# A change to a kernel

A Trainium2 kernel in raw Bass. Each change is traced through the code before it is run; then its result is given, and at the end why.

## The inputs

From the reference program:

~~~python
D_MODEL = 1024
BATCH = 1
SEQ = 256
DEPTH = 1
DEC_BATCH = 8
DEC_SEQ = 4
PAST_LEN = 2048
PAGE_SIZE = 128
D_MIX = D_MODEL
D_RET = D_MIX // 2
D_MOBA = D_MIX - D_RET
RET_HEADS = 4
RET_DK = D_RET // RET_HEADS
RET_DV = D_RET // RET_HEADS
RET_CHUNK = 128
MOBA_HEADS = 8
MOBA_HD = D_MOBA // MOBA_HEADS
MOBA_BLOCK = 256
MOBA_TOPK = 3
MOBA_Q_BLOCK = 64
N_EXPERTS = 32
TOP_K = 4
D_FF = D_MODEL
SWIGLU_LIMIT = 7.0
SWIGLU_ALPHA = 1.702
ROPE_BASE = 10000.0
EPS = 1e-5
D_IN = 4 * D_RET + 3 * D_MOBA
SPLIT_POINTS = (D_RET, 2 * D_RET, 3 * D_RET, 4 * D_RET, 4 * D_RET + D_MOBA, 4 * D_RET + 2 * D_MOBA)
NEG = -1e30
kernel_name = 'hymba_retention_moba_moe_step'
_drawn_inputs = setup_inputs
def setup_inputs(seed: int = 0) -> dict:
    key = jax.random.key(seed)
    ks = jax.random.split(key, 18)
    f32 = jnp.float32
    n_pages = PAST_LEN // PAGE_SIZE
    n_used = DEC_BATCH * n_pages
    n_phys = n_used + n_used // 4
    def nrm(k, shape, s):
        return jax.random.normal(k, shape, f32) * s
    return {
        'x_prompt': nrm(ks[0], (BATCH, SEQ, D_MODEL), 1.0),
        'x_sample': nrm(ks[1], (DEC_BATCH, DEC_SEQ, D_MODEL), 1.0),
        'cache_k': nrm(ks[2], (DEPTH, n_phys, PAGE_SIZE, MOBA_HEADS, MOBA_HD), 1.0),
        'cache_v': nrm(ks[3], (DEPTH, n_phys, PAGE_SIZE, MOBA_HEADS, MOBA_HD), 1.0),
        'state_ret': nrm(ks[4], (DEPTH, DEC_BATCH, RET_HEADS, RET_DK, RET_DV), 0.3),
        'page_table': jax.random.permutation(ks[5], n_phys)[:n_used].reshape(DEC_BATCH, n_pages).astype(jnp.int32),
        'norm1_g': 1.0 + nrm(ks[6], (DEPTH, D_MODEL), 0.02),
        'w_in': nrm(ks[7], (DEPTH, D_MODEL, D_IN), D_MODEL ** -0.5),
        'ret_norm_g': 1.0 + nrm(ks[8], (DEPTH, D_RET), 0.02),
        'w_out': nrm(ks[9], (DEPTH, D_MIX, D_MODEL), D_MIX ** -0.5),
        'norm2_g': 1.0 + nrm(ks[10], (DEPTH, D_MODEL), 0.02),
        'router_w': nrm(ks[11], (DEPTH, D_MODEL, N_EXPERTS), D_MODEL ** -0.5),
        'router_b': nrm(ks[12], (DEPTH, N_EXPERTS), 0.01),
        'w_gate_up': nrm(ks[13], (DEPTH, N_EXPERTS, D_MODEL, 2 * D_FF), D_MODEL ** -0.5),
        'b_gate_up': nrm(ks[14], (DEPTH, N_EXPERTS, 2 * D_FF), 0.01),
        'w_down': nrm(ks[15], (DEPTH, N_EXPERTS, D_FF, D_MODEL), D_FF ** -0.5),
        'b_down': nrm(ks[16], (DEPTH, N_EXPERTS, D_MODEL), 0.01),
        'final_norm_g': 1.0 + nrm(ks[17], (D_MODEL,), 0.02),
    }
def setup_inputs(seed=0):
    import zlib
    import numpy as np
    out = dict(_drawn_inputs(seed))
    spreads = {}
    factors = {'b_gate_up': 8.0, 'b_down': 8.0, 'final_norm_g': 2.853}
    for name, (base, spread) in spreads.items():
        noise = np.random.default_rng([zlib.crc32(name.encode()), seed]).standard_normal(out[name].shape)
        drawn = base * np.exp(spread * noise) if base else spread * noise
        out[name] = __import__('jax').numpy.asarray(drawn.astype(out[name].dtype))
    for name, factor in factors.items():
        out[name] = (out[name] * factor).astype(out[name].dtype)
    return out
~~~

## The kernel

This version passes the check below. Parts that the changes do not touch are left out, as marked.

~~~python
from contextlib import ExitStack
import numpy as np
import concourse.bass as bass
from concourse import mybir
F32 = mybir.dt.float32
I32 = mybir.dt.int32
U32 = mybir.dt.uint32
ALU = mybir.AluOpType
ACT = mybir.ActivationFunctionType
AXX = mybir.AxisListType.X
P = 128
D = 1024
KC = D // P
LP = 256
NS = 32
SEQS = 8
PAGES = 16
TILES = 3
TOK = LP + NS
# ... lines 20 to 98 left out
    table, at = {"late": (first_late, 0)}, 0
# ... lines 100 to 106 left out
    def bank(self):
        return self.banks[self.n % 2]
# ... lines 109 to 126 left out
def build_kernel(nc, t, table, outs):
    with ExitStack() as ctx:
        def sem(name):
            return ctx.enter_context(nc.semaphore(name))
# ... lines 131 to 133 left out
        arena = ctx.enter_context(nc.sbuf_tensor("arena", [P, WORDS], F32))
        psum = ctx.enter_context(nc.psum_tensor("psum", [P, 8, 512], F32))
        def at(start, *dims):
            flat = arena[:, start:start + int(np.prod(dims))]
            if len(dims) == 1:
                return flat
            names = "abcd"[:len(dims)]
            return flat.rearrange(f"p ({' '.join(names)}) -> p {' '.join(names)}",
                                  **dict(zip(names, dims)))
# ... lines 143 to 146 left out
        DN = 16384
# ... lines 148 to 153 left out
        z_rg = at(DN + 3072, TILES, 512)
        turn_2 = at(DN + 4608, TILES, RH, 64)
        z_rv = at(DN + 5376, TILES, 512)
# ... lines 157 to 165 left out
        gain = at(cur, 28); cur += 28
        gain_in = at(cur, P); cur += P
        stat = at(cur, 64); cur += 64
# ... lines 169 to 178 left out
        HT = cur; cur += 2304
        h_t = at(HT, KC, TOK)
        Z = cur; cur += 4608
# ... lines 182 to 186 left out
        mv_s = at(cur, 512); cur += 512
        SR = cur; cur += 4096
        s_raw = at(SR, 2, PAGES * P)
        Q = cur; cur += 3328
        mq_t = at(Q, 4, TOK)
        mk_t = at(Q + 1152, 4, TOK)
        qk = at(Q + 2304, 2, 16, NS)
        MX = cur; cur += 2304
        mix_t = at(MX, KC, TOK)
        gain2_in = at(SR + 256, 256)
        q_own = at(MX + D, 2, 4, NS)
        k_rows = at(MX + D + 256, 2 * PAGES).bitcast(U32)
        v_rows_new = at(MX + D + 288, SEQS, PAGES // 2).bitcast(U32)
        turn_1 = at(MX, TILES, RH, 64)
        q_t32 = at(SR, P)
        o_sb = (at(SR + 1024, 512), mv_s)
        PT = cur; cur += 1024
        pt_sb = at(PT, 2, 512)
        pt_own = at(DN + 7936, 2, P)
        out_s0, out_s1 = mv_s, pt_sb[:, 0, :]
# ... lines 207 to 211 left out
        qdm = at(HT, RH, SEQS, 36)
# ... lines 213 to 219 stand in the diff
        hn = at(Z, TILES, D)
        out2 = at(Z + 3072, D)
        y_quarters = at(Z + 4096, 256)
        gain_quarters = at(SR + 2048, 256)
        same_row = at(SR + 2304, P)
        xt = at(HT, KC, P)
# ... lines 226 to 229 left out
        at_sb = mv_s.rearrange("p (q t) -> p q t", q=4)
# ... lines 231 to 254 left out
        before = at(Q + 1114, 2, 64)
# ... lines 256 to 272 left out
        x_p = t["x_prompt"][0].rearrange("(t p) d -> p t d", p=P)
        x_s = t["x_sample"].rearrange("s i d -> (s i) d")
        w_in = t["w_in"][0].rearrange("(k p) e -> p k e", p=P)
        w_out = t["w_out"][0].rearrange("(k p) e -> p k e", p=P)
# ... lines 277 to 283 left out
        late_in, st2_stored = sem("late_in"), sem("st2_stored")
        consts_in, tables_in, gains_in, pages_in, router_in = map(sem, (
            "consts_in", "tables_in", "gains_in", "pages_in", "router_in"))
        x_in = [sem(f"x_in{i}") for i in range(TILES)]
        win_in = [sem(f"win_in{i}") for i in range(3)]
        v_in = [sem(f"v_in{i}") for i in range(3)]
        k_in = [sem(f"k_in{i}") for i in range(4)]
        v_rows_ready = sem("v_rows_ready")
# ... lines 292 to 303 stand in the diff
        p_bias, p_exp, p_probs = map(sem, ("p_bias", "p_exp", "p_probs"))
        mvs_ready, mk_stored, mv_stored = map(sem, ("mvs_ready", "mk_stored", "mv_stored"))
        rot_done, kdec_ready, qdec_ready, vblk_ready = map(sem, (
            "rot_done", "kdec_ready", "qdec_ready", "vblk_ready"))
        state_new, state_stored, st2_ready = map(sem, ("state_new", "state_stored", "st2_ready"))
        sig_ready, var_ready, std_ready, ret_ready = map(sem, (
            "sig_ready", "var_ready", "std_ready", "ret_ready"))
        wo_full, y_zero, y_ready, y_std, y_rstd, hn_ready = map(sem, (
            "wo_full", "y_zero", "y_ready", "y_std", "y_rstd", "hn_ready"))
        lg_full, d4_ready, e4_ready, gates_ready, rank_full = map(sem, (
            "lg_full", "d4_ready", "e4_ready", "gates_ready", "rank_full"))
        gt_full, rank_ready, moe_zero = map(sem, ("gt_full", "rank_ready", "moe_zero"))
        over_ready, work_ready = sem("over_ready"), sem("work_ready")
        wt_in = [sem(f"wt_in{i}") for i in range(RING)]
        w_used, u_read, esel_ready, hn_copied, quarters_ready = map(sem, (
            "w_used", "u_read", "esel_ready", "hn_copied", "quarters_ready"))
        glu_ready, sigm_ready, a_ready, at_full, at_ready, out_ready = map(sem, (
            "glu_ready", "sigm_ready", "a_ready", "at_full", "at_ready", "out_ready"))
        comb_full, comb_added, sgt_full, sgt_ready = map(sem, (
            "comb_full", "comb_added", "sgt_full", "sgt_ready"))
        lin_ready, selg_eq, qdm_zero = sem("lin_ready"), sem("selg_eq"), sem("qdm_zero")
        sel_ready, selg_ready, xt_full, xt_ready = map(sem, (
            "sel_ready", "selg_ready", "xt_full", "xt_ready"))
        picked_ready = sem("picked_ready")
        sq_ready, f_rstd, yo_ready, stored = map(sem, ("sq_ready", "f_rstd", "yo_ready", "stored"))
        y_placed, out_half, half_in, final_full, sq_quarters = map(sem, (
            "y_placed", "out_half", "half_in", "final_full", "sq_quarters"))
        mark = {}
# ... lines 332 to 343 left out
        def _(pe):
            A = Ring((0, 1), a_full, a_empty)
            V = Ring((2, 3), d_full, d_empty)
            mm, tr = nc.tensor.matmul, nc.tensor.transpose
            def transposes(ring, blocks, rows=P):
                ring.wait_empty(pe)
                b = ring.bank()
                col = 0
                for src in blocks:
                    m = src.shape[1]
                    last = tr(psum[0:m, b, col:col + rows], src, ident[0:rows, 0:rows])
                    col += rows
                return ring.filled(last)
# ... lines 357 to 360 left out
            def stay_awake(bank, times):
                for _ in range(times):
                    mm(psum[:, bank, :].rearrange("p (a b) -> p a b", a=4), ident,
                       ident.unsqueeze(1).broadcast_to([P, 4, P]), start=True, stop=True)
# ... lines 365 to 380 left out
            pe.wait_ge(a_empty, n_x)
            pe.wait_ge(d_empty, V.n)
            def sample_part(b):
                pe.wait_ge(win_in[b % 3], 16 * (b // 3 + 1))
                w = win[:, b % 3]
                A.wait_empty(pe)
                for k in range(KC):
                    for j in range(4):
                        last = mm(psum[NS * j:NS * (j + 1), A.bank(), 0:P],
                                  h_t[:, k, LP:TOK], w[:, k, j * P:(j + 1) * P],
                                  start=k == 0, stop=k == KC - 1)
                return A.filled(last)
            def k_unit(u):
# ... lines 394 to 401 left out
                for x in range(4):
                    for c in range(4):
                        last = mm(psum[NS * c:NS * (c + 1), bank, P * (n % 4):P * (n % 4 + 1)],
# ... lines 405 to 422 stand in the diff
            def slot_transposes(slot):
# ... lines 424 to 426 left out
            stay_awake(5, 2)
            mark["q_sample"] = (a_full, sample_part(0), q_bank)
            prompt_part(0, 0)
# ... lines 430 to 445 stand in the diff
                for c in range(4):
# ... lines 447 to 465 stand in the diff
                n = transposes(A, [s_raw[:, g, 512 * q + 256 * x + r:512 * q + 256 * (x + 1):2]
                                   for x in range(2) for r in range(2)])
                mark[f"pt{v}"] = (a_full, n)
                return n
            def own_transposes(g):
                pe.wait_ge(own_probs, g + 1)
                V.wait_empty(pe)
                tr(psum[0:NS, V.bank(), 0:P], own_s[:, g, :], ident)
                pe.wait_ge(o_recip, g + 1)
                for s in range(4):
                    last = mm(psum[NS * s:NS * (s + 1), V.bank(), P:P + 1], ident[:, s::4], sm[:, g, 50:51],
                              start=True, stop=True)
                return V.filled(last)
            def values(v, n_pt, n_own=None):
                g, q = v // 4, v % 4
                pe.wait_ge(a_empty, n_pt)
                if q == 0:
# ... lines 483 to 488 stand in the diff
                for x in range(2):
                    n = 2 * v + x
                    pe.wait_ge(v_in[n % 3], 64 * (n // 3 + 1))
                    for r in range(2):
                        for s in range(4):
                            j = 2 * x + r
                            last = mm(psum[NS * s:NS * (s + 1), 6 + g, :],
                                      pt_sb[:, v % 2, j * P + s:(j + 1) * P:4],
                                      v_raw(n)[:, s, 512 * r:512 * (r + 1)], start=False,
                                      stop=q == 3 and j == 3, skip_group_check=True)
                    last.then_inc(v_used, 1)
            def o_transposes(g):
                pe.wait_ge(o_norm, g + 1)
# ... lines 502 to 511 stand in the diff
                V.wait_empty(pe)
                heads = HEADS0[4 * u:4 * u + 4] if u < 2 else HEADS1[2 * (u - 2):2 * (u - 2) + 2]
                for n, h in enumerate(heads):
                    r = 64 * (h % 2)
                    tile, w = (0, P) if u < 2 else (1, LP)
                    last = mm(psum[:, V.bank(), n * w:(n + 1) * w],
                              mq_t[r:r + 64, h // 2, tile * P:(tile + 1) * P],
                              mk_t[r:r + 64, h // 2, 0:w], start=True, stop=True)
                V.filled(last)
            values(0, pt, po)
# ... lines 522 to 531 stand in the diff
            for u in range(6):
                n = transposes(V if u % 2 else A, [s_prompt[:, 4 * u + j, :] for j in range(4)])
# ... lines 534 to 540 stand in the diff
                for c in range(2):
                    for u in range(2):
                        h = 2 * (2 * half + c) + u
                        o = psum[64 * u:64 * (u + 1), b, c * LP:(c + 1) * LP]
                        n0, n1 = HEADS0.index(h), 8 + 2 * HEADS1.index(h)
                        mm(o[:, 0:P], z[:, 2, 0, 64 * h:64 * (h + 1)], pt_prompt[:, n0, :],
                           start=True, stop=True)
                        mm(o[:, P:LP], z[:, 2, 0, 64 * h:64 * (h + 1)], pt_prompt[:, n1, :],
                           start=True, stop=False)
                        last = mm(o[:, P:LP], z[:, 2, 1, 64 * h:64 * (h + 1)],
# ... lines 551 to 564 left out
            pt = p_transposes(3)
            values(3, pt)
            evacuated(rt)
            sc = []
            for tile in range(3):
                w = COLS[tile]
                lo = tile * P
                V.wait_empty(pe)
                for h in range(RH):
# ... lines 574 to 581 stand in the diff
                    last = mm(psum[:, ring.bank(), h * P:(h + 1) * P], k_dec[:, tile, h, :],
                              z_rv[:, tile, h * P:(h + 1) * P], start=True, stop=True)
                n = ring.filled(last)
                if tile == 0:
# ... lines 586 to 596 stand in the diff
                              win[:, (7 + half) % 3, k, :], start=k == 4, stop=k == 3,
                              skip_group_check=True)
                return last
            def output_sample(half):
                A.wait_empty(pe)
                for k in range(KC):
                    for j in range(4):
                        last = mm(psum[NS * j:NS * (j + 1), A.bank(), 0:P], mix_t[:, k, LP:TOK],
                                  win[:, (7 + half) % 3, k, j * P:(j + 1) * P],
                                  start=k == 0, stop=k == KC - 1)
                mark[f"w_out_s{half}"] = (a_empty, A.filled(last))
# ... lines 608 to 617 left out
            def sample_retention_output():
                A.wait_empty(pe)
                o = [psum[NS * h:NS * (h + 1), A.bank(), 0:P] for h in range(RH)]
                for h in range(RH):
                    mm(o[h], sc_s[0:NS, h, :], z_rv[0:NS, 2, h * P:(h + 1) * P],
                       start=True, stop=False, skip_group_check=True)
                for s in range(SEQS):
                    for h in range(RH):
                        last = mm(o[h], qdm_flat[:, h, NS * s:NS * (s + 1)], state[:, s, h, :],
                                  start=False, stop=s == SEQS - 1, skip_group_check=True)
                A.filled(last)
# ... lines 629 to 634 stand in the diff
                    V.wait_empty(pe)
                    last = mm(psum[:, V.bank(), :], k_dec[0:NS, 2, h, :],
                              v_blk[0:NS, 4 * half:4 * half + 4, :], start=True, stop=True)
                    V.filled(last)
                mark[f"vblk{h}"] = (V.full, V.n)
            attention, retention = range(4, 8), range(4)
# ... lines 641 to 644 left out
            pt = p_transposes(6)
# ... lines 646 to 648 left out
            pe.wait_ge(a_empty, n_st1)
# ... lines 650 to 658 left out
            pt = p_transposes(7)
# ... lines 660 to 667 left out
            def logits(tile):
                w = COLS[tile]
                for k in range(KC):
                    last = mm(psum[0:w, LOGITS[tile], E * tile:E * (tile + 1)], h2_t[:, k, tile * P:tile * P + w],
                              rw[:, k, :], start=k == 0, stop=k == KC - 1)
                return last
            def norm_transposes(tile):
                for ring, k0 in ((A, 0), (V, 4)):
                    transposes(ring, [hn[:, tile, k * P:(k + 1) * P] for k in range(k0, k0 + 4)])
            evacuated(ret_mix[:1])
            output_part(0, 0, 4, retention).then_inc(wo_full, 1)
            output_part(0, 1, 6, retention).then_inc(wo_full, 1)
            pe.wait_ge(a_empty, A.n)
            pe.wait_ge(d_empty, V.n)
            output_sample(0)
# ... lines 683 to 703 stand in the diff
            pe.wait_ge(late_in, 16)
            def count(tile, lhs, src, **flags):
                return mm(psum[:, 5, E * tile:E * (tile + 1)], lhs, picked[:, src, :],
                          skip_group_check=True, **flags)
            pe.wait_ge(picked_ready, 2)
            count(0, earlier, 0, start=True, stop=True)
# ... lines 710 to 716 stand in the diff
            def gather(n, kk):
                pe.wait_ge(sel_ready, n + 1)
                for m in range(2):
                    for bank in range(2):
                        cols = slice(512 * bank + 256 * kk + m, 512 * bank + 256 * (kk + 1), 2)
                        o = psum[:, 6 + bank, P * (2 * kk + m):P * (2 * kk + m + 1)]
                        for tile in range(2):
                            mm(o, hn[:, tile, cols], sel[:, tile].rearrange("p a b -> p (a b)"),
# ... lines 725 to 902 left out
            pe.wait_ge(bias_in, 48)
# ... lines 904 to 930 left out
        def _(act):
# ... lines 932 to 937 left out
            def copy(out, in_, scale=1.0):
                return nc.scalar.activation(out, in_, ACT.Copy, scale=scale)
            def evacuate(out, rows=P, width=512):
                A.wait_full(act)
                A.emptied(copy(out, psum[0:rows, A.bank(), 0:width]))
            def evacuate_sample(out):
                A.wait_full(act)
# ... lines 945 to 950 stand in the diff
                    ins = copy(dst[:, k, tile * P:tile * P + w],
                               psum[:, A.bank(), n * w:(n + 1) * w], scale=gains[:, k:k + 1])
                A.emptied(ins)
            def evacuate_t(dst, tile):
                w = COLS[tile]
                A.wait_full(act)
                A.emptied(copy(dst[:, 0:4, tile * P:tile * P + w],
# ... lines 958 to 971 left out
            copy(x_sb[0:NS, 2, :], x_sb[0:NS, 2, :], scale=stat[0:NS, 8:9]).then_inc(x_scaled, 1)
            act.wait_ge(d_empty, 1)
# ... lines 974 to 1003 left out
            evacuate_sample(z[0:NS, 0, 2, :])
# ... lines 1005 to 1007 left out
            evacuate_block(z[:, 1])
# ... lines 1009 to 1015 stand in the diff
            act.wait_ge(a_empty, A.n)
            act.wait_ge(qk_zero, 2)
            for u in range(2):
                for g in range(2):
                    dst = q_own[64 * u:64 * (u + 1), g, :, 16 * u:16 * (u + 1)]
                    src = mq_t[64 * u:64 * (u + 1), :, LP + 16 * g:LP + 16 * (g + 1)]
                    ins = copy(dst.rearrange("p c (i s) -> p c s i", i=4), src.rearrange("p c (s i) -> p c s i", s=4))
            ins.then_inc(q_own_ready, 1)
            evacuate_block(z[:, 2])
            evacuate_t(mk_t, 0)
            evacuate_t(mk_t, 1)
# ... lines 1027 to 1050 stand in the diff
                ins = nc.scalar.activation(s_prompt[:, b, :], s_prompt[:, b, :], ACT.Exp,
                                           bias=pm[:, 16 + b:17 + b], scale=SCALE,
# ... lines 1053 to 1056 left out
                                           accum_out=pm[:, 40 + h:41 + h])
            ins.then_inc(p_exp, 1)
# ... lines 1059 to 1065 stand in the diff
                evacuate(pt_prompt[:, 4 * u:4 * u + 4, :].rearrange("p b t -> p (b t)"))
            A.wait_full(act)
            A.emptied(copy(mix_t[:, 4:6, 0:LP], psum[:, A.bank(), :].rearrange("p (c w) -> p c w", c=2)))
# ... lines 1069 to 1082 left out
            wait_all(act, mark["z6"])
# ... lines 1084 to 1091 left out
            def root(n, tile):
                act.wait_ge(y_ready, n + 1)
                link(nc.scalar.activation(hn[:, tile, :], y[:, tile, :], ACT.Square,
                                          accum_out=stat[:, 9 + tile:10 + tile]))
                nc.scalar.activation(stat[:, 12 + tile:13 + tile], stat[:, 9 + tile:10 + tile], ACT.Sqrt,
                                     scale=1.0 / D, bias=const("eps")).then_inc(y_std, 1)
            def scaled(n, tile):
                act.wait_ge(y_rstd, n + 1)
                copy(hn[:, tile, :], y[:, tile, :], scale=stat[:, 15 + tile:16 + tile])\
                    .then_inc(hn_ready, 1)
            root(0, 0)
            evacuate_sample(out_s0[0:NS, :])
            evacuate_sample(out_s1[0:NS, :])
            scaled(0, 0)
# ... lines 1106 to 1115 stand in the diff
            act.wait_ge(d4_ready, 1)
            nc.scalar.activation(top_w, top_w, ACT.Exp).then_inc(e4_ready, 1)
            def gathered(n):
                act.wait_ge(xt_full, n + 1)
                for k in range(KC):
                    ins = copy(xt[:, k, :], psum[:, 6 + k // 4, P * (k % 4):P * (k % 4 + 1)],
                               scale=gain[:, 20 + 4 * (k % 2) + k // 2:21 + 4 * (k % 2) + k // 2])
                ins.then_inc(xt_ready, 1)
            def pair(n, ahead):
                for e in range(2):
# ... lines 1126 to 1128 left out
                    copy(at_sb.rearrange("p q t -> p (q t)"), psum[:, 5, :]).then_inc(at_ready, 1)
                    if e == 0:
                        act.wait_ge(sgt_full, n + 2)
                        copy(sgt, psum[:, 7, 0:TILES * P]).then_inc(sgt_ready, 1)
# ... lines 1133 to 1139 left out
            def last_pair(n):
                for e in range(2):
# ... lines 1142 to 1144 left out
                    copy((at_last if e else at_sb).rearrange("p q t -> p (q t)"), psum[:, 5, :]).then_inc(at_ready, 1)
                    if e == 0:
                        act.wait_ge(sgt_full, n + 2)
                        copy(sgt, psum[:, 0, 0:TILES * P]).then_inc(sgt_ready, 1)
# ... lines 1149 to 1151 left out
                copy(out2[0:64, 512:1024], psum[64:128, 2, :]).then_inc(out_ready, 1)
                act.wait_ge(w_used, n * 12 + 12)
                copy(out2[64:128, 0:512], psum[0:64, 1, :]).then_inc(out_ready, 1)
# ... lines 1155 to 1169 left out
            nc.scalar.activation(squares[:, 0:256], psum[:, 0, 0:256], ACT.Square,
                                 accum_out=stat[:, 52:53]).then_inc(sq_quarters, 1)
# ... lines 1172 to 1179 left out
        def _(dve):
# ... lines 1181 to 1190 left out
            def evacuate_sample(out):
                V.wait_full(dve)
                for j in range(4):
                    ins = v.tensor_copy(out[:, P * j:P * (j + 1)], psum[NS * j:NS * (j + 1), V.bank(), 0:P])
                V.emptied(ins)
            def evacuate_scaled(dst, w, tile, chunks, gains):
                V.wait_full(dve)
                for n, k in enumerate(chunks):
                    ins = v.tensor_scalar(dst[:, k, tile * P:tile * P + w],
                                          psum[:, V.bank(), n * w:(n + 1) * w],
                                          gains[:, k:k + 1], None, ALU.mult)
                V.emptied(ins)
# ... lines 1203 to 1216 left out
            v.reciprocal(stat[:, 8:9], stat[:, 5:6]).then_inc(x_rstd, 1)
            dve.wait_ge(d_empty, 1)
# ... lines 1219 to 1221 left out
            v.reciprocal(stat[:, 6:8], stat[:, 3:5]).then_inc(x_rstd, 1)
# ... lines 1223 to 1273 left out
            def normalise(g):
                dve.wait_ge(v_used, 8 * (g + 1))
                v.tensor_scalar(o_sb[g], psum[:, 6 + g, :], sm[:, g, 51:52], None, ALU.mult).then_inc(o_norm, 1)
# ... lines 1277 to 1290 left out
            def evacuate_own(g):
                w = sm[:, g, :]
                V.wait_full(dve)
                v.tensor_copy(w[:, 51:52], psum[:, V.bank(), P:P + 1])
                V.emptied(v.tensor_copy(pt_own[0:NS, g, :], psum[0:NS, V.bank(), 0:P]))
# ... lines 1296 to 1334 left out
            dve.wait_ge(d_empty, n)
            v.reduce_max(pm[:, 0:8], s_prompt[:, 0:8, :], axis=AXX)
            link(v.reduce_max(pm[:, 8:16], s_prompt[:, 8:24, :].rearrange("p (h b) t -> p h (b t)", h=8), axis=AXX))
            v.tensor_scalar(pm[:, 16:32], pm[:, 0:16], -SCALE, None, ALU.mult).then_inc(p_bias, 1)
# ... lines 1339 to 1341 left out
            v.tensor_tensor(q_dec, rot_q[:, 1:3], qd[:, 1:3].unsqueeze(3).broadcast_to([P, 2, RH, P]),
                            ALU.mult).then_inc(qdec_ready, 1)
# ... lines 1344 to 1361 left out
            v.tensor_tensor(k_dec, rot_k, kd.unsqueeze(3).broadcast_to([P, TILES, RH, P]),
                            ALU.mult).then_inc(kdec_ready, 1)
# ... lines 1364 to 1368 left out
            V.emptied(v.tensor_copy(
                qdm[:, :, :, 0:4],
                psum[:, V.bank(), 0:P].rearrange("p (h s i) -> p h s i", h=RH, s=SEQS)))
            for tile in range(2):
                V.wait_full(dve)
                V.emptied(v.tensor_tensor(sc_p[:, tile].rearrange("p h t -> p (h t)"), psum[:, V.bank(), :],
                                          const("decay"), ALU.mult))
# ... lines 1376 to 1381 stand in the diff
                ins = v.scalar_tensor_tensor(st2[:, h, :], st1[:, h, :], GAMMA[h] ** P,
# ... lines 1383 to 1389 stand in the diff
                for half in range(2):
                    V.wait_full(dve)
                    s = state[:, 4 * half:4 * half + 4, h, :]
                    V.emptied(v.scalar_tensor_tensor(
                        s, s, GAMMA[h] ** 4, psum[:, V.bank(), :].rearrange("p (s d) -> p s d", s=4),
                        ALU.mult, ALU.add))
            dve.wait_ge(state_in, 16)
# ... lines 1397 to 1411 left out
            link(v.tensor_tensor(sg, sg, zg, ALU.mult))
            link(v.tensor_tensor(ro, ro, sg, ALU.mult))
            dve.wait_ge(std_ready, 1)
            link(v.reciprocal(red, stat[:, 36:48]))
            v.tensor_tensor(tm, ro, red.unsqueeze(2).broadcast_to([P, 12, P]), ALU.mult)\
                .then_inc(ret_ready, 1)
            new_states(3)
            dve.wait_ge(d_empty, V.n)
            dve.sem_inc(state_new, 1)
# ... lines 1421 to 1427 stand in the diff
                v.reciprocal(stat[:, 15 + tile:16 + tile], stat[:, 12 + tile:13 + tile]).then_inc(y_rstd, 1)
            dve.wait_ge(wo_full, 1)
            v.tensor_tensor(y[:, 0, lo], psum[:, 4, :], y[:, 0, lo], ALU.add)
# ... lines 1431 to 1436 stand in the diff
            v.tensor_tensor(y[0:NS, 2, hi], out_s1[0:NS, :], y[0:NS, 2, hi], ALU.add).then_inc(y_ready, 1)
            inverse(1, 2)
# ... lines 1439 to 1448 stand in the diff
                wide = [P, TILES, 2, SLOTS]
# ... lines 1450 to 1457 left out
                v.tensor_tensor(dst, dst, w, ALU.mult).then_inc(selg_ready, 1)
# ... lines 1459 to 1461 left out
            for tile in (0, 2, 1):
                w = COLS[tile]
                dve.wait_ge(lg_full, 2 if tile == 1 else 1)
# ... lines 1465 to 1501 left out
            v.tensor_tensor(gates[:, :, 0:E], gates[:, :, 0:E], valid, ALU.mult).then_inc(gates_ready, 1)
# ... lines 1503 to 1514 left out
            def pair(n, ahead, gates_of_both_first=False):
                for e in range(2):
# ... lines 1517 to 1530 left out
                    v.tensor_tensor(a_sb, l_sb, sg_sb, ALU.mult).then_inc(a_ready, 1)
# ... lines 1532 to 1571 left out
            dve.wait_ge(fg_in, 16)
# ... lines 1573 to 1614 left out
            def final_norm(n, tile, dst, src, gains):
# ... lines 1616 to 1619 left out
                v.scalar_tensor_tensor(dst, src, r, gains, ALU.mult, ALU.mult).then_inc(yo_ready, 1)
# ... lines 1621 to 1625 left out
        def _(pool):
# ... lines 1627 to 1645 left out
            def v_set(n):
# ... lines 1647 to 1650 left out
                if n == 8:
                    pool.wait_ge(*mark["block6"])
# ... lines 1653 to 1657 left out
            def v_block(h):
                if h:
                    pool.wait_ge(*mark[f"vblk{h - 1}"])
                g_.tensor_tensor(v_blk[0:NS],
                                 z_rv[0:NS, 2, h * P:(h + 1) * P].unsqueeze(1).broadcast_to([NS, SEQS, P]),
                                 const("seq_mask")[0:NS].unsqueeze(2).broadcast_to([NS, SEQS, P]),
                                 ALU.mult).then_inc(vblk_ready, 1)
# ... lines 1665 to 1667 left out
            pool.wait_ge(*mark["block6"])
# ... lines 1669 to 1671 left out
                v_set(n)
# ... lines 1673 to 1678 stand in the diff
            v_block(1)
# ... lines 1680 to 1695 left out
            pool.wait_ge(*mark["w_out"])
# ... lines 1697 to 1701 left out
        def _(sp):
            head = table["lane"][0] + 2
            sp.dma_start(consts[:, 0:head], t["shape_consts"][:, 0:head]).then_inc(consts_in, 16)
            sp.dma_start(x_sb[0:NS, 2, :], x_s).then_inc(x_in[2], 16)
            sp.dma_start(x_sb[:, 0, :], x_p[:, 0, :]).then_inc(x_in[0], 16)
# ... lines 1707 to 1711 left out
            sp.dma_start(x_sb[:, 1, :], x_p[:, 1, :]).then_inc(x_in[1], 16)
# ... lines 1713 to 1728 left out
            wait_all(sp, mark["z1"])
# ... lines 1730 to 1732 left out
            wait_all(sp, mark["z2"])
# ... lines 1734 to 1738 left out
            sp.dma_start(state.rearrange("p s h v -> p (s h) v"),
                         t["state_ret"][0].rearrange("s h k v -> k (s h) v")).then_inc(state_in, 16)
# ... lines 1741 to 1750 left out
            sp.wait_ge(kdec_ready, 1)
# ... lines 1752 to 1763 stand in the diff
            sp.wait_ge(v_used, V_SETS)
# ... lines 1765 to 1772 left out
            for b in range(2):
                sp.dma_start(bgu[E * b:E * (b + 1)],
                             t["b_gate_up"][0].rearrange("e (g b c) -> b e g c", g=2, b=2)[b]).then_inc(bias_in, 16)
            load_turn(5)
            sp.wait_ge(moe_zero, 1)
            sp.dma_start(out2[0:E, :], t["b_down"][0]).then_inc(bias_in, 16)
            sp.wait_ge(*mark["w_out"])
# ... lines 1780 to 1839 left out
~~~

## The check

Each version is built for the chip and then run in the instruction-level simulator with its race detector on. The run must end, and the outputs must be finite and agree with the reference within bounds. A version can fail by a data race, a semaphore race, a deadlock, NaN or inf, wrong values, a read of memory that it has not written, or a refusal by the build. The simulator fills memory that was never written with NaN and refuses most reads of bytes that still belong to an earlier tile.

## Change 1, to the kernel above

~~~diff
--- before.py
+++ after.py
@@ -213,7 +213,7 @@
         qdm_flat = at(HT, RH, 288)
         qd_t = at(HT + 1152, RH, P)
         st2 = at(HT + 1664, RH, P)
-        v_blk = at(SR, SEQS, P)
+        v_blk = at(DN, SEQS, P)
         y = at(SR, TILES, D)
         f_gain = at(SR + 3072, D)
         h2_t = at(HT, KC, TOK)
@@ -292,12 +292,13 @@
         k_rows_ready, k_trans, k_scored = map(sem, ("k_rows_ready", "k_trans", "k_scored"))
         qt_ready, qk_zero, qk_ready, q_own_ready, o_recip = map(sem, (
             "qt_ready", "qk_zero", "qk_ready", "q_own_ready", "o_recip"))
-        state_in, y_in, fg_in, bias_in = map(sem, ("state_in", "y_in", "fg_in", "bias_in"))
+        state_in, y_in, y_s_in, fg_in, bias_in = map(sem, ("state_in", "y_in", "y_s_in", "fg_in", "bias_in"))
         a_full, a_empty, d_full, d_empty = map(sem, ("a_full", "a_empty", "d_full", "d_empty"))
         act_step, dve_step, pool_step = map(sem, ("act_step", "dve_step", "pool_step"))
         zeroed = sem("zeroed")
         x_rms, x_rstd, x_scaled = map(sem, ("x_rms", "x_rstd", "x_scaled"))
         own_full, own_ready = sem("own_full"), sem("own_ready")
+        sample_full, sample_empty = sem("sample_full"), sem("sample_empty")
         s_evac = sem("s_evac")
         soft_bias, probs_ready, own_probs = map(sem, ("soft_bias", "probs_ready", "own_probs"))
         v_used, o_norm = sem("v_used"), sem("o_norm")
@@ -405,18 +406,26 @@
                                   qk[:, g, 4 * c + x, :], kt[:, 4 * c + x, :],
                                   start=x == 0, stop=x == 3)
                 last.then_inc(k_scored, 1)
-            def prompt_part(b, tile):
+            def prompt_part(b, tile, sample=False):
                 units = UNITS_IN[2 * b + tile]
                 first = sum(UNITS_IN[0:2 * b + tile])
                 pe.wait_ge(win_in[b % 3], 16 * (b // 3 + 1))
                 w = win[:, b % 3]
                 A.wait_empty(pe)
                 bank = A.bank()
+                if sample and b > 1:
+                    pe.wait_ge(sample_empty, b - 1)
                 for k in range(KC):
                     last = mm(psum[:, bank, :], h_t[:, k, tile * P:(tile + 1) * P],
                               w[:, k, :], start=k == 0, stop=k == KC - 1)
                     if k == KC - 1:
                         n = A.filled(last)
+                    if sample:
+                        for j in range(4):
+                            last = mm(psum[NS * j:NS * (j + 1), 7, 0:P], h_t[:, k, LP:TOK],
+                                      w[:, k, j * P:(j + 1) * P], start=k == 0, stop=k == KC - 1)
+                        if k == KC - 1:
+                            last.then_inc(sample_full, 1)
                     for u in range(first + units * k // KC, first + units * (k + 1) // KC):
                         k_unit(u)
                 return n
@@ -430,16 +439,15 @@
             mq = prompt_part(0, 1)
             mark["block0"] = (a_full, A.n)
             prompt_part(1, 0)
-            prompt_part(1, 1)
-            mk = sample_part(1)
-            mark["block1"] = (a_full, A.n)
-            mark["z1"] = [(a_empty, mk)]
+            prompt_part(1, 1, sample=True)
+            mark["block1"] = (sample_full, 1)
+            mark["z1"] = [(sample_empty, 1)]
             pe.wait_ge(a_empty, mq)
             slot_transposes(0)
             prompt_part(2, 0)
-            pe.wait_ge(a_empty, mk)
+            pe.wait_ge(sample_empty, 1)
             mkt = slot_transposes(1)
-            prompt_part(2, 1)
+            prompt_part(2, 1, sample=True)
             pe.wait_ge(q_own_ready, 1)
             pe.wait_ge(a_empty, mkt[2])
             for g in range(2):
@@ -447,19 +455,16 @@
                     last = mm(psum[NS * c:NS * (c + 1), 5, NS * g:NS * (g + 1)],
                               q_own[:, g, c, :], mk_t[:, c, LP:TOK], start=True, stop=True)
             last.then_inc(own_full, 1)
-            mv = sample_part(2)
-            mark["block2"] = (a_full, A.n)
-            mark["z2"] = [(a_empty, mv)]
+            mark["block2"] = (sample_full, 2)
+            mark["z2"] = [(sample_empty, 2)]
             prompt_part(3, 0)
-            prompt_part(3, 1)
-            n_rq = sample_part(3)
-            mark["block3"] = (a_full, A.n)
-            mark["z3"] = [(a_empty, n_rq)]
+            prompt_part(3, 1, sample=True)
+            mark["block3"] = (sample_full, 3)
+            mark["z3"] = [(sample_empty, 3)]
             prompt_part(4, 0)
-            prompt_part(4, 1)
-            n_rk = sample_part(4)
-            mark["block4"] = (a_full, A.n)
-            mark["z4"] = [(a_empty, n_rk)]
+            prompt_part(4, 1, sample=True)
+            mark["block4"] = (sample_full, 4)
+            mark["z4"] = [(sample_empty, 4)]
             def p_transposes(v):
                 g, q = v // 4, v % 4
                 pe.wait_ge(probs_ready, g + 1)
@@ -483,6 +488,8 @@
                     pe.wait_ge(s_evac, 8)
                     pe.wait_ge(d_empty, n_own)
                     pe.wait_ge(mvs_ready, 1)
+                    if g:
+                        pe.wait_ge(sample_empty, 6)
                     for s in range(4):
                         mm(psum[NS * s:NS * (s + 1), 6 + g, :], pt_own[0:NS, g, s::4],
                            mv_s[0:NS, :], start=True, stop=False, skip_group_check=True)
@@ -502,10 +509,9 @@
                 n = transposes(V, [o_sb[g][:, c * P:(c + 1) * P] for c in range(4)])
                 mark[f"o_t{g}"] = (d_full, n)
             prompt_part(5, 0)
-            prompt_part(5, 1)
-            n_rv = sample_part(5)
-            mark["block5"] = (a_full, A.n)
-            mark["z5"] = [(a_empty, n_rv)]
+            prompt_part(5, 1, sample=True)
+            mark["block5"] = (sample_full, 5)
+            mark["z5"] = [(sample_empty, 5)]
             pt = p_transposes(0)
             po = own_transposes(0)
             for u in range(6):
@@ -522,10 +528,9 @@
             prompt_part(6, 0)
             pt = p_transposes(1)
             values(1, pt)
-            prompt_part(6, 1)
-            n_rg = sample_part(6)
-            mark["block6"] = (a_full, A.n)
-            mark["z6"] = [(a_empty, n_rg)]
+            prompt_part(6, 1, sample=True)
+            mark["block6"] = (sample_full, 6)
+            mark["z6"] = [(sample_empty, 6)]
             pt = p_transposes(2)
             values(2, pt)
             pe.wait_ge(p_probs, 1)
@@ -534,7 +539,7 @@
             mark["prompt_t"] = [(A.full, A.n), (V.full, V.n)]
             pe.wait_ge(a_empty, A.n)
             pe.wait_ge(d_empty, V.n)
-            pe.wait_ge(a_empty, mv)
+            pe.wait_ge(sample_empty, 2)
             for half, ring in ((0, A), (1, V)):
                 ring.wait_empty(pe)
                 b = ring.bank()
@@ -574,8 +579,10 @@
                     last = mm(psum[0:w, V.bank(), h * w:(h + 1) * w], rk_t[:, h, lo:lo + w],
                               rq_t[:, h, lo:lo + w], start=True, stop=True)
                 sc.append(V.filled(last))
+            mark["sc"] = (d_full, sc[2])
+            po = own_transposes(1)
             pe.wait_ge(kdec_ready, 1)
-            pe.wait_ge(a_empty, n_rv)
+            pe.wait_ge(sample_empty, 5)
             for tile, ring in ((0, A), (1, V)):
                 ring.wait_empty(pe)
                 for h in range(RH):
@@ -586,11 +593,9 @@
                     n_st1 = n
                     mark["st1"] = (a_empty, n)
             pt = p_transposes(4)
-            po = own_transposes(1)
             values(4, pt, po)
             o_transposes(0)
             pt = p_transposes(5)
-            values(5, pt)
             def output_part(tile, half, bank, chunks):
                 for k in chunks:
                     last = mm(psum[:, bank, :], mix_t[:, k, tile * P:(tile + 1) * P],
@@ -629,6 +634,7 @@
             pe.wait_ge(d_empty, sc[2])
             pe.wait_ge(state_in, 16)
             sample_retention_output()
+            values(5, pt)
             def sample_state(h):
                 pe.wait_ge(vblk_ready, h + 1)
                 for half in range(2):
@@ -683,21 +689,22 @@
             output_sample(1)
             output_part(1, 0, 5, retention).then_inc(wo_full, 1)
             output_part(1, 1, 7, attention)
+            output_part(1, 1, 7, retention).then_inc(wo_full, 1)
+            mark["w_out"] = (wo_full, 4)
             pe.wait_ge(hn_ready, 1)
             norm_transposes(0)
+            n_0 = (A.n, V.n)
             pe.wait_ge(hn_ready, 2)
-            transposes(A, [hn[0:NS, 2, k * P:(k + 1) * P] for k in range(KC)], NS)
-            output_part(1, 1, 7, retention).then_inc(wo_full, 1)
-            mark["w_out"] = (wo_full, 4)
-            pe.wait_ge(a_empty, A.n)
-            pe.wait_ge(d_empty, V.n)
+            n_2 = transposes(A, [hn[0:NS, 2, k * P:(k + 1) * P] for k in range(KC)], NS)
+            pe.wait_ge(a_empty, n_0[0])
+            pe.wait_ge(d_empty, n_0[1])
             pe.wait_ge(router_in, 32)
             logits(0)
-            logits(2).then_inc(lg_full, 1)
-            stay_awake(V.bank(), 1)
             pe.wait_ge(hn_ready, 3)
             norm_transposes(1)
-            stay_awake(A.bank(), 1)
+            pe.wait_ge(a_empty, n_2)
+            logits(2).then_inc(lg_full, 1)
+            stay_awake(7, 1)
             pe.wait_ge(a_empty, A.n)
             pe.wait_ge(d_empty, V.n)
             logits(1).then_inc(lg_full, 1)
@@ -710,7 +717,6 @@
             count(1, ones, 0, start=False, stop=False)
             count(2, ones, 0, start=False, stop=False)
             count(2, earlier, 2, start=False, stop=False)
-            stay_awake(V.bank(), 1)
             pe.wait_ge(picked_ready, 3)
             count(1, earlier, 1, start=False, stop=True)
             count(2, ones, 1, start=False, stop=True).then_inc(rank_full, 1)
@@ -945,6 +951,13 @@
                 for j in range(4):
                     ins = copy(out[:, P * j:P * (j + 1)], psum[NS * j:NS * (j + 1), A.bank(), 0:P])
                 A.emptied(ins)
+            samples = [0]
+            def evacuate_block_sample(out):
+                samples[0] += 1
+                act.wait_ge(sample_full, samples[0])
+                for j in range(4):
+                    ins = copy(out[:, P * j:P * (j + 1)], psum[NS * j:NS * (j + 1), 7, 0:P])
+                ins.then_inc(sample_empty, 1)
             def evacuate_scaled(dst, w, tile, chunks, gains):
                 A.wait_full(act)
                 for n, k in enumerate(chunks):
@@ -1009,7 +1022,7 @@
             evacuate_scores(1)
             evacuate_block(z[:, 1], 1)
             evacuate_scores(2)
-            evacuate_sample(z[0:NS, 1, 2, :])
+            evacuate_block_sample(z[0:NS, 1, 2, :])
             evacuate_t(mq_t, 0)
             evacuate_t(mq_t, 1)
             evacuate_t(mq_t, 2)
@@ -1027,24 +1040,24 @@
             evacuate_t(mk_t, 2)
             evacuate_block(z[:, 2], 1)
             evacuate_scores(3)
-            evacuate_sample(z[0:NS, 2, 2, :])
-            act.wait_ge(a_empty, A.n)
+            evacuate_block_sample(z[0:NS, 2, 2, :])
+            act.wait_ge(sample_empty, 2)
             copy(mv_s[0:NS, :], z[0:NS, 2, 2, :]).then_inc(mvs_ready, 1)
             evacuate_block(z[:, 0])
             evacuate_scores(4)
             evacuate_block(z[:, 0], 1)
             evacuate_scores(5)
-            evacuate_sample(z[0:NS, 0, 2, :])
+            evacuate_block_sample(z[0:NS, 0, 2, :])
             act.wait_ge(mk_stored, 32)
             evacuate_block(z[:, 1])
             evacuate_scores(6)
             evacuate_block(z[:, 1], 1)
             evacuate_scores(7)
-            evacuate_sample(z[0:NS, 1, 2, :])
+            evacuate_block_sample(z[0:NS, 1, 2, :])
             evacuate_block(z_rv)
             probabilities(0)
             evacuate_block(z_rv, 1)
-            evacuate_sample(z_rv[0:NS, 2, :])
+            evacuate_block_sample(z_rv[0:NS, 2, :])
             evacuate_pt(0)
             act.wait_ge(p_bias, 1)
             for b in range(MH):
@@ -1059,7 +1072,7 @@
             evacuate_block(z_rg)
             evacuate_pt(1)
             evacuate_block(z_rg, 1)
-            evacuate_sample(z_rg[0:NS, 2, :])
+            evacuate_block_sample(z_rg[0:NS, 2, :])
             evacuate_pt(2)
             probabilities(1)
             for u in range(0, 6, 2):
@@ -1106,10 +1119,9 @@
             root(1, 2)
             scaled(1, 2)
             act.wait_ge(st2_stored, 16)
+            root(2, 1)
             evacuate_scaled(h2_t, P, 0, range(4), gain[:, 8:16])
             evacuate_scaled(h2_t, NS, 2, range(KC), gain[:, 8:16])
-            root(2, 1)
-            scaled(2, 1)
             evacuate_scaled(h2_t, P, 1, range(4), gain[:, 8:16])
             act.wait_ge(hn_ready, 2)
             copy(hn[NS:2 * NS, 2, :], hn[0:NS, 2, :]).then_inc(hn_copied, 1)
@@ -1376,6 +1388,7 @@
             V.wait_full(dve)
             V.emptied(v.tensor_tensor(sc_s[0:NS].rearrange("p h t -> p (h t)"), psum[0:NS, V.bank(), 0:P],
                                       const("decay_s")[0:NS], ALU.mult))
+            evacuate_own(1)
             V.wait_full(dve)
             dve.wait_ge(*mark["st1"])
             for h in range(RH):
@@ -1383,7 +1396,6 @@
                                              psum[:, V.bank(), h * P:(h + 1) * P], ALU.mult, ALU.add)
             dve.wait_ge(d_empty, V.emptied(ins))
             dve.sem_inc(st2_ready, 1)
-            evacuate_own(1)
             normalise(0)
             heads_to_mix(0)
             def new_states(h):
@@ -1421,7 +1433,7 @@
             normalise(1)
             evacuate_scaled(mix_t, P, 1, range(4), gain[:, 16:20])
             heads_to_mix(1)
-            dve.wait_ge(y_in, 32)
+            dve.wait_ge(y_in, 16)
             lo, hi = slice(0, 512), slice(512, D)
             def inverse(n, tile):
                 dve.wait_ge(y_std, n + 1)
@@ -1431,6 +1443,7 @@
             dve.wait_ge(wo_full, 2)
             v.tensor_tensor(y[:, 0, hi], psum[:, 6, :], y[:, 0, hi], ALU.add).then_inc(y_ready, 1)
             inverse(0, 0)
+            dve.wait_ge(y_s_in, 16)
             dve.wait_ge(*mark["w_out_s0"])
             v.tensor_tensor(y[0:NS, 2, lo], out_s0[0:NS, :], y[0:NS, 2, lo], ALU.add)
             dve.wait_ge(*mark["w_out_s1"])
@@ -1439,10 +1452,12 @@
             dve.wait_ge(wo_full, 3)
             v.tensor_tensor(y[:, 1, lo], psum[:, 5, :], y[:, 1, lo], ALU.add)
             dve.wait_ge(st2_stored, 16)
-            evacuate_scaled(h2_t, P, 0, range(4, 8), gain[:, 8:16])
             dve.wait_ge(wo_full, 4)
             v.tensor_tensor(y[:, 1, hi], psum[:, 7, :], y[:, 1, hi], ALU.add).then_inc(y_ready, 1)
+            evacuate_scaled(h2_t, P, 0, range(4, 8), gain[:, 8:16])
             inverse(2, 1)
+            dve.wait_ge(y_rstd, 3)
+            v.tensor_scalar(hn[:, 1, :], y[:, 1, :], stat[:, 16:17], None, ALU.mult).then_inc(hn_ready, 1)
             evacuate_scaled(h2_t, P, 1, range(4, 8), gain[:, 8:16])
             def one_hot(n, slots, first, gated):
                 dst = selg if gated else sel
@@ -1673,6 +1688,7 @@
             pool.wait_ge(tables_in, 16)
             pool.wait_ge(*mark["pt3"])
             wait_all(pool, mark["z5"])
+            pool.wait_ge(*mark["sc"])
             v_block(0)
             v_set(12)
             v_set(13)
@@ -1752,12 +1768,13 @@
             sp.dma_start(rw, t["router_w"][0].rearrange("(k p) e -> p k e", p=P)).then_inc(router_in, 16)
             sp.dma_start(rb, t["router_b"][0:1].partition_broadcast(P).rearrange("p a e -> p (a e)"))\
                 .then_inc(router_in, 16)
+            sp.wait_ge(*mark["pt3"])
+            sp.dma_start(y[:, 0:2, :], x_p).then_inc(y_in, 16)
             sp.wait_ge(v_used, V_SETS - 2)
             load_turn(0)
             sp.wait_ge(*mark["pt7"])
             sp.wait_ge(y_zero, 1)
-            sp.dma_start(y[:, 0:2, :], x_p).then_inc(y_in, 16)
-            sp.dma_start(y[0:NS, 2, :], x_s).then_inc(y_in, 16)
+            sp.dma_start(y[0:NS, 2, :], x_s).then_inc(y_s_in, 16)
             sp.dma_start(f_gain, t["final_norm_g"].partition_broadcast(P)).then_inc(fg_in, 16)
             sp.wait_ge(v_used, V_SETS - 1)
             load_turn(1)
~~~

### Trace

1. The diff, hunk by hunk.
 - `v_blk` moves from SR to DN (1024 words).
 - `y_s_in`, `sample_full` and `sample_empty` are new semaphores.
 - `prompt_part(..., sample=True)` interleaves sample matmuls into bank 7. The `sample_part(1..6)` calls go, and marks block1-6 and z1-z6 change semaphore.
 - `values` with g=1 gains `sample_empty >= 6`.
 - The waits on `mv` and `n_rv` become `sample_empty` 2 and 5.
 - `own_transposes(1)` and DVE `evacuate_own(1)` move before the st1 use; `mark["sc"]` is new.
 - `values(5, pt)` moves after `sample_retention_output()`.
 - The output tail is reordered: `w_out`, logits, `stay_awake(7, 1)`.
 - ACT gets `evacuate_block_sample`. `root(2, 1)` moves up, and the scaling of tile 1 moves to DVE.
 - DVE waits on `y_in` become 16, plus `y_s_in` 16.
 - Pool waits on `sc` before `v_block(0)`.
 - SP loads `y[:, 0:2, :]` after `pt3`, rather than after `pt7` and `y_zero`.

2. Sample counts. `sample_full` is incremented in blocks 1 to 6, giving 1..6. On ACT, `samples[0]` counts 1..6 in the calls z 1, z 2, z 0, z 1, z_rv, z_rg, and each adds 1 to `sample_empty`. In block b > 1 PE waits for `sample_empty` b-1: block 2 waits 1, block 4 waits 3, block 6 waits 5. Each reuse of bank 7 thus follows ACT's copy of the previous block. The wait sits after `A.wait_empty`; ACT's next evacuations in order release it, with `evacuate_scores` between them. Nothing there needs the waiting matmul group. Closed.

3. Does bank 7 meet another user? `values` opens bank `6 + g`. For g=1 it waits `sample_empty` 6, so every sample copy is finished. The `bank` of `k_unit` lies in left-out lines, so its relation to bank 7 cannot be settled here. Within bank 7 the four j outputs lie in different quadrants, `start=k == 0` touches each quadrant once per group, and each 32-partition output clears only its own quadrant. Closed as far as printed.

4. Marks. `block1 = (sample_full, 1)` fires on the last sample matmul, issued after the last prompt matmul. The Trainium skill states that MATMULs complete in program order, so this covers the reads of `win`. `z1 = [(sample_empty, 1)]` comes from ACT's last copy of that tile, after its block copies. The PE uses of mk and mv wait for 1 and 2, and `z_rv` uses wait for 5. Closed.

5. V ring order after the move. PE fills sc tiles 0, 1, 2, then own(1), then st1 tile 1. DVE consumes sc_p twice, sc_s, `evacuate_own(1)`, then `V.wait_full` for the state matmul. The orders match. `own_transposes(1)` needs `own_probs` 2 and `o_recip` 2, whose producers are left out. ACT's `probabilities(1)` precedes its later work and does not wait on this printed step. No cycle shows.

6. `values(5, pt)` after `sample_retention_output`. `pt_sb[:, 1]` is read by it, and `p_transposes(6)` follows, whose copy goes to slot 0, last read by `values(4)`. The wait in between, `state_in` 16, comes from an SP load issued after z2. Closed.

7. `v_blk` at DN, 1024 words. `z_rg` begins at DN+3072, so the two do not meet. The lower DN names are left out; the new `sc` wait (sc[2], after the last score matmul) orders Pool behind PE's score reads. The readers are the sample_state matmuls behind `vblk_ready`. Nothing printed contradicts it.

8. The early y load. `sp.wait_ge(*mark["pt3"])` is followed by `sp.dma_start(y[:, 0:2, :], x_p)`. `y = at(SR, TILES, D)`, so rows 0 and 1 cover SR to SR+2048 on all 128 partitions. `s_raw = at(SR, 2, 2048)` puts g=0 exactly on SR..SR+2048, and pt3 (v=3, g=0, q=3) is the last transpose of that half. So s_raw is released correctly, and `v_blk`, formerly SR..SR+1024, has been moved away.

9. Is anything else in SR..SR+2048 live then? `o_sb = (at(SR + 1024, 512), mv_s)` is not in the diff, so `o_sb[0]` still occupies SR+1024..SR+1536, the first 512 columns of `y[:, 1, :]`. DVE `normalise(0)` waits `v_used >= 8`, which needs `values(0)` to `values(3)`, two increments each. Then it writes `o_sb[0]`. PE `o_transposes(0)` waits `o_norm >= 1` and reads `o_sb[0]` in four transposes, after `values(4)`.

10. Is the DMA ordered with that? `values(3, pt)` is issued after pt3 is filled, so `normalise(0)` always lies after pt3. The load's last printed gates are `kdec_ready` 1 and pt3; neither follows `o_transposes(0)`. In the other direction, DVE's first printed wait on `y_in` is `dve.wait_ge(y_in, 16)`, after `normalise(1)` and `heads_to_mix(1)`, much later than `normalise(0)`. No printed wait makes DVE hold for the load's completion. The later SP wait `v_used >= V_SETS - 2` now stands after the load. Before the change the load stood behind pt7; those transposes follow `o_transposes(0)` in PE order, so its reads were finished.

11. Consequence. The DMA write to SR+1024..SR+1536 and DVE's write of the same words are unordered, and PE's reads through `o_transposes(0)` are unordered with the DMA too. If the load lands first, DVE's attention output replaces half of x in y tile 1, and the residual is wrong. If it lands between `normalise(0)` and the transposes, the mix input holds x. The detector has two conflicting accesses whichever way timing falls.

12. Tail. `hn[:, 1, :]` on DVE follows `y_rstd` 3, which follows ACT's `root(2, 1)` writing that tile as Square scratch. The third `hn_ready` increment follows ACT's first two through `y_std`. `stay_awake(7, 1)` comes after `hn_ready` 3, which follows DVE's read of bank 7. `root(2, 1)` waits `y_ready` 3, which DVE raises before its own `evacuate_scaled` of tile 0. These close.

13. `y_s_in`: only tile 2 uses it, and its load still waits for pt7 and `y_zero`. Closed.

14. Weighing. The overlap of `y[:, 1, 0:512]` with `o_sb[0]` rests entirely on printed lines and stands on every schedule as an unordered pair. Wrong values would be its later effect, and the unseen `k_unit` bank is only an open question. The forecast is that the race detector reports the y load against the `o_sb[0]` write or its transposes.

Verdict before the run: it fails with a data race (chance of passing: 4 in 100).

### Result

The version failed with a data race.

~~~text
RaceCondition: Single-core race (core 0)
WRITE(arena) without proper synchronization with prior op WRITE(arena) that updates y_in to 16, but this WRITE only waited on y_in >= 0. The prior op is SDMA packets on HWDGE queue of SP (qSPDynamicHW) engines 0,1,2,3,4,5,6,7,8,9,10,11,12,13,14,15 (#25 on engine 0).
Prior Instruction I-4489 :  SP DMACopy wait:S[a_full]>=36 out=[dt.float32@arena_set+42370:[[53176, 128], [1024, 2], [1, 1024]]] in=[dt.float32@x_prompt_set:[[1024, 128], [131072, 2], [1, 1024]]] queue=qSPDynamicHW mode=Copy oob_is_err=True cce_op=AluOpType.bypass single_packet=False ant_dge_precooked=True  update:S[y_in]+=16
Current Instruction I-3544 : DVE TensorScalarPtr wait:S[v_used]>=8 out=[dt.float32@arena_set+43394:[[53176, 128], [1, 512]]] in=[dt.float32@psum_set+3072:[[4096, 128], [1, 512]], dt.float32@arena_set+34549:[[53176, 128], [1, 1]]] op0=AluOpType.mult reverse0=False op1=AluOpType.bypass reverse1=False apply_transpose=False is_tensor_scalar_addr=False is_scalar_tensor_tensor=False is_tensor_tensor_scan=False negate_second_output=False  update:S[o_norm]++1
~~~

## Trying a fix

Steps 9 to 11 found it. I-4489 is the `y_in` load at arena 42370, released by `pt3` (`a_full` 36). I-3544 is `normalise(0)` writing 43394, which is SR+1024, the start of `o_sb[0]`. The load has to follow `o_transposes(0)`, and `mark["o_t0"]` already counts its four reads.

~~~diff
--- before.py
+++ after.py
@@ -1769,5 +1769,5 @@
             sp.dma_start(rb, t["router_b"][0:1].partition_broadcast(P).rearrange("p a e -> p (a e)"))\
                 .then_inc(router_in, 16)
-            sp.wait_ge(*mark["pt3"])
+            sp.wait_ge(*mark["o_t0"])
             sp.dma_start(y[:, 0:2, :], x_p).then_inc(y_in, 16)
             sp.wait_ge(v_used, V_SETS - 2)
~~~

`o_t0` follows `o_norm` 1 and the last PE read of `o_sb[0]`, and PE order puts the `pt3` transposes before it, so both owners of the words are finished. SP's next wait, `V_SETS - 2`, likely needs `values(6)`, which comes later on PE, so no cycle should arise. The load still precedes the `pt7` gate and `y_in` stays at 16. The remaining risk is a hidden second fault, such as the left-out users of DN under `v_blk`. Chance of passing: 84 in 100.

The patched version passed the check.

The run confirms that the new gate closes the race and that no second fault shows; the patched version was not run on a chip. The patch cures the fault, because the load now follows the last read of `o_sb[0]`. It gives up the part of the early start between `pt3` and `o_t0`, also for y tile 0, which does not overlap `o_sb[0]`. That SP's next wait needs `values(6)` rests on the left-out `V_SETS`.

## Why change 1 failed

The gate on a load into a reused region has to follow every earlier use of the loaded words by a compute engine, through whichever view. Here `y[:, 1, 0:512]` and `o_sb[0]` are the same words, and `pt3` shows only that the first half of `s_raw` has been read. Before the change, pt7 protected these words, since its transposes follow `o_transposes(0)` in PE order.

A chip could be harmed too: the Trainium skill's architecture page calls unsynchronised concurrent access to one memory a real hazard (not run).

The trace in hindsight. The forecast was right. Steps 8 to 11 decided it, and they hold. The message confirms the first pair that step 11 names, the load against the DVE write. The second pair, the load against the reads of `o_transposes(0)`, follows from the printed lines but is not named in the message.

Step 3 left the bank of `k_unit` open, and step 7 left the other names in DN open. Step 6 rests partly on left-out SP lines. The run of the patched version, which changes one line, reports no fault in any of these places in the simulator.

To carry over. When a load into a reused region is issued earlier, list every view over its destination bytes, unchanged aliases included. Check that the new gate follows, for each one, the last access that has to come before the load, not just that of the buffer that the gate was chosen for. An access that belongs after the load has to be ordered behind its completion instead.
